# A change to a kernel

A Trainium2 kernel in Tile for eight cores. Each change is traced through the code before it is run; then its result is given, and at the end why.

## The inputs

From the reference program:

~~~python
D_MODEL = 1024
BATCH = 1
SEQ = 256
DEPTH = 2
F32 = jnp.float32
NORM_EPS = 1e-6
PLE_DIM = 256
A_HEADS = 8
A_KV_HEADS = 2
HEAD_DIM = 64
ROPE_DIM = HEAD_DIM // 4
ROPE_THETA = 500000.0
IDX_HEADS = 4
IDX_DIM = 64
TOPK_MAX = 256
Q_BLOCK = 128
LRU_WIDTH = 512
LRU_BLOCKS = 8
CONV_W = 4
LRU_C = 8.0
EVEN_IN = A_HEADS * HEAD_DIM + 2 * A_KV_HEADS * HEAD_DIM + IDX_HEADS * IDX_DIM + IDX_DIM + IDX_HEADS + 2 * LRU_WIDTH
EVEN_MIX = A_HEADS * HEAD_DIM + LRU_WIDTH
SSD_INNER = 2 * D_MODEL
SSD_HEAD_DIM = 64
SSD_HEADS = SSD_INNER // SSD_HEAD_DIM
SSD_GROUPS = 4
SSD_STATE = 128
SSD_CHUNK = 128
SSD_CONV_CH = SSD_INNER + 2 * SSD_GROUPS * SSD_STATE
ODD_IN = SSD_INNER + SSD_CONV_CH + SSD_HEADS
D_FF = 3584
N_EXPERTS = 8
TOP_K = 2
kernel_name = 'hybrid_dsa_rglru_ssd_moe_ple'
~~~

The reference program's inputs, by name, type and shape, before any split over the cores:

~~~text
x: bfloat16 [1, 256, 1024]
p: bfloat16 [2, 1, 256, 256]
e_mix_norm: bfloat16 [1024]
e_w_in: bfloat16 [1024, 2116]
e_lru_conv_w: bfloat16 [4, 512]
e_lru_conv_b: bfloat16 [512]
e_lru_wa: bfloat16 [8, 64, 64]
e_lru_ba: bfloat16 [512]
e_lru_wx: bfloat16 [8, 64, 64]
e_lru_bx: bfloat16 [512]
e_lru_lambda: bfloat16 [512]
e_w_out: bfloat16 [1024, 1024]
e_ffn_norm: bfloat16 [1024]
e_ffn_wg: bfloat16 [1024, 3584]
e_ffn_wu: bfloat16 [1024, 3584]
e_ffn_wd: bfloat16 [3584, 1024]
e_ple_proj: bfloat16 [256, 1024]
e_ple_gate_norm: bfloat16 [1024]
e_ple_gate: bfloat16 [1024, 1024]
o_mix_norm: bfloat16 [1024]
o_w_in: bfloat16 [1024, 5152]
o_conv_w: bfloat16 [4, 3072]
o_conv_b: bfloat16 [3072]
o_dt_bias: bfloat16 [32]
o_a_log: bfloat16 [32]
o_d_skip: bfloat16 [32]
o_gnorm: bfloat16 [2048]
o_w_out: bfloat16 [2048, 1024]
o_moe_norm: bfloat16 [1024]
o_router: bfloat16 [1024, 8]
o_exp_wg: bfloat16 [8, 1024, 3584]
o_exp_wu: bfloat16 [8, 1024, 3584]
o_exp_wd: bfloat16 [8, 3584, 1024]
o_ple_proj: bfloat16 [256, 1024]
o_ple_gate_norm: bfloat16 [1024]
o_ple_gate: bfloat16 [1024, 1024]
final_norm: bfloat16 [1024]
~~~

## The kernel

This version passes the check below.

~~~python
import numpy as np
import ml_dtypes
import concourse.bass as bass
from concourse import mybir
F32 = mybir.dt.float32
BF = mybir.dt.bfloat16
AF = mybir.ActivationFunctionType
OP = mybir.AluOpType
AX = mybir.AxisListType
ALL = ("core_a", "core_b", "hbm")
GROUPS = [list(range(8))]
EPS = 1e-6
DBG = None
def input_shard_spec():
    return {
        "p": (None, None, ALL, None),
        "e_lru_conv_w": (None, ALL),
        "e_lru_conv_b": (ALL,),
        "e_lru_wa": (ALL, None, None),
        "e_lru_ba": (ALL,),
        "e_lru_wx": (ALL, None, None),
        "e_lru_bx": (ALL,),
        "e_lru_lambda": (ALL,),
        "e_ffn_wg": (None, ALL),
        "e_ffn_wu": (None, ALL),
        "e_ffn_wd": (ALL, None),
        "o_dt_bias": (ALL,),
        "o_a_log": (ALL,),
        "o_d_skip": (ALL,),
        "o_exp_wg": (ALL, None, None),
        "o_exp_wu": (ALL, None, None),
        "o_exp_wd": (ALL, None, None),
    }
def _tables():
    bf = ml_dtypes.bfloat16
    i = np.arange(128)
    ident = np.eye(128, dtype=np.float32)
    perm = np.zeros((128, 128), np.float32)
    for b in (0, 64):
        for d in range(8):
            perm[b + d + 8, b + d] = -1.0
            perm[b + d, b + d + 8] = 1.0
    tri = (i[:, None] <= i[None, :]).astype(np.float32)
    ones = np.ones((128, 128), np.float32)
    negm = np.where(i[:, None] > i[None, :], -30000.0, 0.0).astype(np.float32)
    cb = np.concatenate([ident, perm, tri, ones, ones / 1024.0, ones / 512.0, negm], 1).astype(bf)
    half = 8
    inv = 500000.0 ** (-np.arange(half, dtype=np.float64) / half)
    ang = np.arange(256)[None, :] * inv[:, None]
    cos = np.ones((128, 256), np.float32)
    sin = np.zeros((128, 256), np.float32)
    for b in (0, 64):
        cos[b:b + 8] = np.cos(ang)
        cos[b + 8:b + 16] = np.cos(ang)
        sin[b:b + 8] = np.sin(ang)
        sin[b + 8:b + 16] = np.sin(ang)
    mneg = np.zeros((128, 384), np.float32)
    up = np.where(i[None, :] > i[:, None], -1e30, 0.0)
    mneg[:, 0:128] = up
    mneg[:, 256:384] = up
    cf = np.concatenate([cos, sin, mneg, perm, ident], 1).astype(np.float32)
    return cb, cf, np.eye(8, dtype=np.float32)
def kernel(tc, ins, outs):
    nc = tc.nc
    V, S, T, G, Q = nc.vector, nc.scalar, nc.tensor, nc.gpsimd, nc.sync
    pid = Q.partition_id()
    cb_np, cf_np, eye_np = _tables()
    cb_d = nc.inline_tensor(cb_np, name="tab_bf")
    cf_d = nc.inline_tensor(cf_np, name="tab_f32")
    eye_d = nc.inline_tensor(eye_np, name="tab_eye")
    import contextlib
    es = contextlib.ExitStack()
    with es:
        wp = es.enter_context(tc.sbuf_pool(name="w", bufs=1))
        cp = es.enter_context(tc.sbuf_pool(name="c", bufs=1))
        pp = es.enter_context(tc.psum_pool(name="ps", bufs=8))
        NSLOT = 14
        def ps(name="ps", dt=F32):
            t = pp.tile([128, 512] if dt == F32 else [128, 1024], dt, name=name, tag="ps")
            return t
        def slot(name):
            return wp.tile([128, 4096], BF, name=name, tag="w", bufs=NSLOT)
        def sb(shape, dt=F32, name="t", tag=None, bufs=None):
            kw = {}
            if tag:
                kw["tag"] = tag
            if bufs:
                kw["bufs"] = bufs
            return cur[-1].tile(shape, dt, name=name, **kw)
        cur = [cp]
        phase = [None]
        def open_phase(name):
            phase[0] = tc.sbuf_pool(name=name, bufs=1, reuse_waits="tile")
            cur.append(phase[0].__enter__())
        def close_phase():
            phase[0].__exit__(None, None, None)
            cur.pop()
        def per(*a, **k):
            cur.append(cp)
            t = sb(*a, **k)
            cur.pop()
            return t
        def dbg(name, ap):
            if DBG is not None:
                d = nc.dram_tensor("dbg_" + name, list(ap.shape), ap.dtype)
                DBG.append(name)
                nc.sync.dma_start(out=d[:], in_=ap)
        cb = sb([128, 896], BF, "cb")
        S.dma_start(out=cb[:], in_=cb_d[:, :])
        ident, perm, tri, ones = (cb[:, 128 * j:128 * j + 128] for j in range(4))
        triones = cb[:, 256:512]
        o1024, o512, negm = (cb[:, 128 * j:128 * j + 128] for j in (4, 5, 6))
        open_phase("phA")
        x = ins["x"][0]
        xt = sb([128, 2, 1024], BF, "xt", tag="big4", bufs=1)
        for j in range(2):
            Q.dma_start(out=xt[:, j, :], in_=x[128 * j:128 * j + 128, :])
        va = sb([128, 128], BF, "va")
        V.memset(va[:], 0.0)
        S.dma_start(out=va[0:8, :], in_=ins["e_mix_norm"][:].rearrange("(k p) -> k p", p=128))
        S.dma_start(out=va[8:12, 0:64], in_=ins["e_lru_conv_w"][:, :])
        for n, key in enumerate(("e_lru_conv_b", "e_lru_ba", "e_lru_bx", "e_lru_lambda")):
            S.dma_start(out=va[12 + n:13 + n, 0:64], in_=ins[key][:].unsqueeze(0))
        cf = sb([128, 1024], F32, "cf")
        S.dma_start(out=cf[:], in_=cf_d[:, 0:1024])
        idf = per([128, 128], F32, "idf")
        S.dma_start(out=idf[:], in_=cf_d[:, 1024:1152])
        cosT, sinT, mneg, permf, identf = cf[:, 0:256], cf[:, 256:512], cf[:, 512:896], cf[:, 896:1024], idf[:]
        ew = ins["e_w_in"].rearrange("(k p) f -> p k f", p=128)
        WC = 708
        ein = []
        for hlf in range(2):
            t = slot(f"ein{hlf}")
            t3 = t[:, 0:4 * WC].rearrange("p (k f) -> p k f", k=4)
            src = ew[:, 4 * hlf:4 * hlf + 4]
            kv = (pid // 4) * 64
            Q.dma_start(out=t3[:, :, 0:64], in_=src[:, :, bass.ds(pid * 64, 64)])
            Q.dma_start(out=t3[:, :, 64:128], in_=src[:, :, bass.ds(kv + 512, 64)])
            Q.dma_start(out=t3[:, :, 128:448], in_=src[:, :, 768:1088])
            Q.dma_start(out=t3[:, :, 448:512], in_=src[:, :, 1024:1088])
            Q.dma_start(out=t3[:, :, 512:576], in_=src[:, :, bass.ds(pid * 64 + 1604, 64)])
            Q.dma_start(out=t3[:, :, 576:640], in_=src[:, :, bass.ds(pid * 64 + 1092, 64)])
            Q.dma_start(out=t3[:, :, 640:704], in_=src[:, :, bass.ds(kv + 640, 64)])
            Q.dma_start(out=t3[:, :, 704:708], in_=src[:, :, 1088:1092])
            ein.append(t3)
        def einw(k, lo, hi):
            return ein[k // 4][:, k % 4, lo:hi]
        lruw = sb([64, 2, 64], BF, "lruw")
        S.dma_start(out=lruw[:, 0, :], in_=ins["e_lru_wa"][0])
        S.dma_start(out=lruw[:, 1, :], in_=ins["e_lru_wx"][0])
        xo = per([32, 1024], BF, "xo")
        Q.dma_start(out=xo[:], in_=x[bass.ds(pid * 32, 32), :])
        pt = per([32, 2, 256], BF, "pt")
        Q.dma_start(out=pt[:], in_=ins["p"][:, 0].rearrange("l t f -> t l f"))
        vb = per([128, 128], BF, "vb")
        V.memset(vb[:], 0.0)
        for n, key in enumerate(("e_ffn_norm", "e_ple_gate_norm", "o_mix_norm", "o_moe_norm", "o_ple_gate_norm", "final_norm")):
            Q.dma_start(out=vb[8 * n:8 * n + 8, :], in_=ins[key][:].rearrange("(k p) -> k p", p=128))
        Q.dma_start(out=vb[48:64, :], in_=ins["o_gnorm"][:].rearrange("(k p) -> k p", p=128))
        grp = (pid // 2) * 128
        Q.dma_start(out=vb[64:72, :], in_=ins["o_conv_w"][:, bass.ds(pid * 256, 256)].rearrange("k (m p) -> k m p", p=128))
        Q.dma_start(out=vb[72:76, :], in_=ins["o_conv_w"][:, bass.ds(grp + 2048, 128)])
        Q.dma_start(out=vb[76:80, :], in_=ins["o_conv_w"][:, bass.ds(grp + 2560, 128)])
        Q.dma_start(out=vb[80:82, :], in_=ins["o_conv_b"][bass.ds(pid * 256, 256)].rearrange("(m p) -> m p", p=128))
        Q.dma_start(out=vb[82:83, :], in_=ins["o_conv_b"][bass.ds(grp + 2048, 128)].unsqueeze(0))
        Q.dma_start(out=vb[83:84, :], in_=ins["o_conv_b"][bass.ds(grp + 2560, 128)].unsqueeze(0))
        for m in range(2):
            Q.dma_start(out=vb[84 + m:85 + m, :].rearrange("o (h q) -> o h q", h=2),
                        in_=ins["o_d_skip"][2 * m:2 * m + 2].unsqueeze(0).unsqueeze(2).to_broadcast([1, 2, 64]))
        dtb = per([128, 2, 4], BF, "dtb")
        Q.dma_start(out=dtb[:, 0, :], in_=ins["o_dt_bias"][:].unsqueeze(0).to_broadcast([128, 4]))
        Q.dma_start(out=dtb[:, 1, :], in_=ins["o_a_log"][:].unsqueeze(0).to_broadcast([128, 4]))
        oneh = per([128, 8], F32, "oneh")
        Q.dma_start(out=oneh[:], in_=eye_d[bass.ds(pid, 1), :].to_broadcast([128, 8]))
        rout = per([128, 8, 8], BF, "rout")
        Q.dma_start(out=rout[:], in_=ins["o_router"].rearrange("(k p) e -> p k e", p=128))
        def w3(t, k, f, parts=128):
            return t[0:parts, 0:k * f].rearrange("p (k f) -> p k f", k=k)
        eout = [w3(slot(f"eout{j}"), 4, 1024) for j in range(2)]
        for j in range(2):
            Q.dma_start(out=eout[j][0:64], in_=ins["e_w_out"][256 * j:256 * j + 256, :].rearrange("(k p) f -> p k f", p=64))
            Q.dma_start(out=eout[j][64:128], in_=ins["e_w_out"][512 + 256 * j:768 + 256 * j, :].rearrange("(k p) f -> p k f", p=64))
        fg = w3(slot("fg"), 8, 448)
        Q.dma_start(out=fg, in_=ins["e_ffn_wg"].rearrange("(k p) f -> p k f", p=128))
        fu = w3(slot("fu"), 8, 448)
        Q.dma_start(out=fu, in_=ins["e_ffn_wu"].rearrange("(k p) f -> p k f", p=128))
        fd = w3(slot("fd"), 4, 1024, 112)
        Q.dma_start(out=fd, in_=ins["e_ffn_wd"].rearrange("(k p) f -> p k f", p=112))
        prj = w3(slot("prj"), 4, 1024)
        Q.dma_start(out=prj[:, 0:2], in_=ins["e_ple_proj"].rearrange("(k p) f -> p k f", p=128))
        Q.dma_start(out=prj[:, 2:4], in_=ins["o_ple_proj"].rearrange("(k p) f -> p k f", p=128))
        def load4(name, src, n):
            r = []
            for j in range(n):
                t = w3(slot(f"{name}{j}"), 4, 1024)
                Q.dma_start(out=t, in_=src[512 * j:512 * j + 512, :].rearrange("(k p) f -> p k f", p=128))
                r.append(t)
            return r
        epg = load4("epg", ins["e_ple_gate"], 2)
        OC = 772
        oin = []
        ow = ins["o_w_in"].rearrange("(k p) f -> p k f", p=128)
        for hlf in range(2):
            t = slot(f"oin{hlf}")
            t3 = t[:, 0:4 * OC].rearrange("p (k f) -> p k f", k=4)
            src = ow[:, 4 * hlf:4 * hlf + 4]
            Q.dma_start(out=t3[:, :, 0:256], in_=src[:, :, bass.ds(pid * 256, 256)])
            Q.dma_start(out=t3[:, :, 256:512], in_=src[:, :, bass.ds(pid * 256 + 2048, 256)])
            Q.dma_start(out=t3[:, :, 512:640], in_=src[:, :, bass.ds(grp + 4096, 128)])
            Q.dma_start(out=t3[:, :, 640:768], in_=src[:, :, bass.ds(grp + 4608, 128)])
            Q.dma_start(out=t3[:, :, 768:772], in_=src[:, :, bass.ds(pid * 4 + 5120, 4)])
            oin.append(t3)
        oout = load4("oout", ins["o_w_out"], 4)
        xg_, xu_, xd_ = [], [], []
        for j in range(7):
            for lst, key in ((xg_, "o_exp_wg"), (xu_, "o_exp_wu")):
                t = w3(slot(f"{key}{j}"), 8, 512)
                Q.dma_start(out=t, in_=ins[key][0, :, 512 * j:512 * j + 512].rearrange("(k p) f -> p k f", p=128))
                lst.append(t)
        xd_ = load4("xd", ins["o_exp_wd"][0], 7)
        opg = load4("opg", ins["o_ple_gate"], 2)
        def vecT(src, n, name):
            p = ps(name + "_ps", BF)
            T.transpose(p[:, 0:128], src[:], ident)
            t = sb([128, n], F32, name)
            V.tensor_copy(t[:], p[:, 0:n])
            return t
        vaT = vecT(va, 16, "vaT")
        g_mix = vaT[:, 0:8]
        I32 = mybir.dt.int32
        MAGIC = float(0x5F3759DF)
        def rsqrt(out, v, shape, tag):
            y = out
            V.tensor_scalar(y.bitcast(I32), v.bitcast(I32), 1, None, OP.logical_shift_right)
            V.tensor_scalar(y.bitcast(I32), y.bitcast(I32), -1.0, MAGIC, OP.mult, OP.add)
            t = per(shape, F32, "nt" + tag, tag="nt" + tag, bufs=2)
            for _ in range(2):
                V.tensor_tensor(t[:], y, y, OP.mult)
                V.scalar_tensor_tensor(t[:], t[:], -0.5, v, OP.mult, OP.mult)
                V.scalar_tensor_tensor(y, t[:], 1.5, y, OP.add, OP.mult)
        hT = sb([128, 8, 256], BF, "hT")
        hlo = sb([128, 8, 256], BF, "hlo")
        for k in range(8):
            p = ps("tp", BF)
            for j in range(2):
                T.transpose(p[:, 128 * j:128 * j + 128], xt[:, j, 128 * k:128 * k + 128], ident)
            S.activation(hT[:, k, :], p[:, 0:256], AF.Copy, scale=g_mix[:, k:k + 1])
            V.scalar_tensor_tensor(hlo[:, k, :], p[:, 0:256], g_mix[:, k:k + 1], hT[:, k, :], OP.mult, OP.subtract)
        ss = sb([128, 2], F32, "ss")
        rst = sb([128, 2], F32, "rst")
        junk = sb([128, 1024], BF, "junk")
        for j in range(2):
            S.activation(junk[:], xt[:, j, :], AF.Square, accum_out=ss[:, j:j + 1])
        V.tensor_scalar(ss[:], ss[:], 1.0 / 1024, EPS, OP.mult, OP.add)
        rsqrt(rst[:], ss[:], [128, 2], "1")
        pb = ps("rbc")
        for j in range(2):
            T.matmul(pb[:, 128 * j:128 * j + 128], rst[:, j:j + 1].to_broadcast([128, 128]), identf, start=True, stop=True)
        rbc = sb([128, 256], F32, "rbc")
        S.copy(rbc[:], pb[:, 0:256])
        cosr = sb([128, 256], F32, "cosr")
        G.tensor_tensor(cosr[:], cosT, rbc[:], OP.mult)
        sinr = sb([128, 256], F32, "sinr")
        G.tensor_tensor(sinr[:], sinT, rbc[:], OP.mult)
        def proj0(lo, hi, both=False):
            p = ps("in0")
            terms = [(hT, k) for k in range(8)] + ([(hlo, k) for k in range(8)] if both else [])
            for n, (src, k) in enumerate(terms):
                T.matmul(p[0:hi - lo, 0:256], einw(k, lo, hi), src[:, k, :], start=n == 0, stop=n == len(terms) - 1)
            return p
        def rope(p, cs, sn, dt, pm):
            qb = sb([128, 256], dt, "qb", tag="qb", bufs=3)
            S.copy(qb[:], p[:, 0:256])
            pr = ps("rot")
            T.matmul(pr[:, 0:256], pm, qb[:], start=True, stop=True)
            t1 = sb([128, 256], F32, "t1", tag="t1", bufs=2)
            G.tensor_tensor(t1[:], qb[:], cs, OP.mult)
            t2 = sb([128, 256], F32, "t2", tag="t2", bufs=2)
            V.tensor_tensor(t2[:], pr[:, 0:256], sn, OP.mult)
            return t1, t2
        roped = []
        for n, (lo, hi) in enumerate(((128, 256), (256, 384), (384, 512))):
            cs, sn = (cosr[:], sinr[:]) if n == 2 else (cosT, sinT)
            t1, t2 = rope(proj0(lo, hi, True), cs, sn, F32, permf)
            r = sb([128, 256], F32, f"roped{n}")
            V.tensor_tensor(r[:], t1[:], t2[:], OP.add)
            roped.append(r)
        t1, t2 = rope(proj0(0, 128), cosr[:], sinr[:], BF, perm)
        qh = sb([64, 256], BF, "qh")
        kk = sb([64, 256], BF, "kk")
        V.tensor_tensor(qh[:], t1[0:64, :], t2[0:64, :], OP.add)
        V.tensor_tensor(kk[:], t1[64:128, :], t2[64:128, :], OP.add)
        vv = sb([128, 2, 64], BF, "vv")
        wi = sb([128, 2, 4], F32, "wi")
        for j in range(2):
            p = ps("vps")
            for k in range(8):
                T.matmul(p[:, 0:68], hT[:, k, 128 * j:128 * j + 128], einw(k, 640, 708), start=k == 0, stop=False)
            for k in range(8):
                T.matmul(p[:, 64:68], hlo[:, k, 128 * j:128 * j + 128], einw(k, 704, 708), start=False, stop=k == 7)
            S.activation(vv[:, j, :], p[:, 0:64], AF.Copy, scale=rst[:, j:j + 1])
            V.tensor_copy(wi[:, j, :], p[:, 64:68])
        score = []
        for j in range(2):
            W = 128 * (j + 1)
            moff = 0 if j == 0 else 128
            acc = sb([128, W], F32, f"score{j}")
            for h in range(4):
                b0 = 64 * (h % 2)
                p = ps("idx")
                T.matmul(p[:, 0:W], roped[h // 2][b0:b0 + 64, 128 * j:128 * j + 128], roped[2][b0:b0 + 64, 0:W], start=True, stop=True)
                r = sb([128, 256], F32, "relu", tag="relu", bufs=3)
                S.activation(r[:, 0:W], p[:, 0:W], AF.Relu)
                V.scalar_tensor_tensor(acc[:], r[:, 0:W], wi[:, j, h:h + 1], mneg[:, moff:moff + W] if h == 0 else acc[:], OP.mult, OP.add)
            score.append(acc)
            dbg(f"score{j}", acc[:])
        plru = proj0(512, 640)
        xr = sb([64, 260], F32, "xr")
        V.memset(xr[:, 0:4], 0.0)
        V.tensor_tensor(xr[:, 4:260], plru[0:64, 0:256], rbc[0:64, :], OP.mult)
        gl = sb([64, 256], F32, "gl")
        V.tensor_tensor(gl[:], plru[64:128, 0:256], rbc[64:128, :], OP.mult)
        S.activation(gl[:], gl[:], AF.Gelu_apprx_tanh)
        lr = vaT[0:64, :]
        xc = sb([64, 256], F32, "xc")
        V.tensor_scalar(xc[:], xr[:, 4:260], lr[:, 11:12], lr[:, 12:13], OP.mult, OP.add)
        for k in range(3):
            V.scalar_tensor_tensor(xc[:], xr[:, 1 + k:257 + k], lr[:, 8 + k:9 + k], xc[:], OP.mult, OP.add)
        xcb = sb([64, 256], BF, "xcb")
        G.tensor_copy(xcb[:], xc[:])
        sm = sb([64, 8], F32, "sm")
        V.tensor_scalar(sm[:, 0:2], lr[:, 13:15], 0.5, None, OP.mult)
        V.scalar_tensor_tensor(sm[:, 2:3], lr[:, 15:16], -1.0, lr[:, 15:16], OP.mult, OP.min)
        S.activation(sm[:, 3:4], sm[:, 2:3], AF.Exp)
        S.activation(sm[:, 4:5], sm[:, 3:4], AF.Ln, bias=1.0)
        V.tensor_scalar(sm[:, 5:6], lr[:, 15:16], -1.0, 0.0, OP.mult, OP.max)
        V.tensor_tensor(sm[:, 6:7], sm[:, 4:5], sm[:, 5:6], OP.add)
        V.tensor_scalar(sm[:, 6:7], sm[:, 6:7], 4.0, None, OP.mult)
        V.tensor_scalar(sm[:, 7:8], sm[:, 6:7], -1.0, None, OP.mult)
        pg = ps("lrug")
        T.matmul(pg[0:64, 0:256], lruw[:, 0, :], xcb[:], start=True, stop=True)
        T.matmul(pg[0:64, 256:512], lruw[:, 1, :], xcb[:], start=True, stop=True)
        tr = sb([64, 256], F32, "tr")
        ti = sb([64, 256], F32, "ti")
        S.activation(tr[:], pg[0:64, 0:256], AF.Tanh, bias=sm[:, 0:1], scale=0.5)
        S.activation(ti[:], pg[0:64, 256:512], AF.Tanh, bias=sm[:, 1:2], scale=0.5)
        aa = sb([64, 256], F32, "aa")
        S.activation(aa[:], tr[:], AF.Exp, bias=sm[:, 7:8], scale=sm[:, 7:8])
        ta = sb([64, 256], F32, "ta")
        S.activation(ta[:], tr[:], AF.Tanh, bias=sm[:, 6:7], scale=sm[:, 6:7])
        a2 = sb([64, 256], F32, "a2")
        G.tensor_tensor(a2[:], aa[:], aa[:], OP.mult)
        V.scalar_tensor_tensor(a2[:], a2[:], 1.0, ta[:], OP.add, OP.mult)
        S.activation(a2[:], a2[:], AF.Sqrt, scale=0.25)
        V.scalar_tensor_tensor(ti[:], ti[:], 1.0, xc[:], OP.add, OP.mult)
        G.tensor_tensor(a2[:], a2[:], ti[:], OP.mult)
        hs = sb([64, 256], F32, "hs")
        V.tensor_tensor_scan(hs[:], aa[:], a2[:], 0.0, OP.mult, OP.add)
        mix = per([128, 256], BF, "mix")
        V.tensor_tensor(mix[64:128, :], hs[:], gl[:], OP.mult)
        oT = ps("oT")
        for j in range(2):
            W = 128 * (j + 1)
            moff = 0 if j == 0 else 128
            acc = score[j]
            m8 = sb([128, 8], F32, "m8", tag="m8", bufs=2)
            for r in range(8):
                V.max(m8[:], acc[:])
                V.match_replace(acc[:], m8[:], acc[:], -3e38)
            V.tensor_scalar(acc[:], acc[:], -2e38, -1e30, OP.is_gt, OP.mult)
            G.tensor_tensor(acc[:], acc[:], mneg[:, moff:moff + W], OP.add)
            pl = ps("lg")
            T.matmul(pl[:, 0:W], qh[0:64, 128 * j:128 * j + 128], kk[:, 0:W], start=True, stop=True)
            lg = sb([128, 256], F32, "lgs", tag="lgs", bufs=2)
            V.scalar_tensor_tensor(lg[:, 0:W], pl[:, 0:W], 0.125, acc[:], OP.mult, OP.add)
            st = sb([128, 4], F32, "st", tag="st", bufs=2)
            V.reduce_max(st[:, 0:1], lg[:, 0:W], axis=AX.X)
            V.tensor_scalar(st[:, 1:2], st[:, 0:1], -1.0, None, OP.mult)
            pe = sb([128, 256], BF, "pe", tag="pe", bufs=2)
            S.activation(pe[:, 0:W], lg[:, 0:W], AF.Exp, bias=st[:, 1:2], accum_out=st[:, 2:3])
            V.reciprocal(st[:, 3:4], st[:, 2:3])
            V.tensor_scalar(pe[:, 0:W], pe[:, 0:W], st[:, 3:4], None, OP.mult)
            ptp = ps("pT", BF)
            for i in range(j + 1):
                T.transpose(ptp[:, 128 * i:128 * i + 128], pe[:, 128 * i:128 * i + 128], ident)
            pT = sb([128, 256], BF, "pTs", tag="pTs", bufs=2)
            S.copy(pT[:, 0:W], ptp[:, 0:W])
            for i in range(j + 1):
                T.matmul(oT[0:64, 128 * j:128 * j + 128], vv[:, i, :], pT[:, 128 * i:128 * i + 128], start=i == 0, stop=i == j)
        V.tensor_copy(mix[0:64, :], oT[0:64, 0:256])
        dbg("mix", mix[:])
        close_phase()
        def xchg(out_t, in_ap, **pat):
            with tc.collective(replica_groups=GROUPS, shared_outs=[out_t[:]], sems=1) as cc:
                (recv,) = cc.sems
                inc = cc.remote_dma_broadcast_einops(out_t[:], in_ap, remote_sem=recv, **pat)
                cc.wait_inc(recv, inc, acquire=[out_t[:]])
        def a2a(out_t, in_t):
            xchg(out_t, in_t[:], rearrange="R p S f -> S p R f")
        def ag(out_t, in_ap):
            xchg(out_t, in_ap, repeat="R p f -> S p R f")
        vbT = vecT(vb, 86, "vbT")
        g_ffn, g_eple, g_omix, g_moe, g_ople, g_fin = (vbT[:, 8 * n:8 * n + 8] for n in range(6))
        g_gn = vbT[:, 48:64]
        dg = sb([128, 16, 128], BF, "dg")
        for i in range(4):
            for k in range(4):
                col = 64 + 2 * k + i if i < 2 else 72 + 4 * (i - 2) + k
                G.tensor_scalar(dg[:, 4 * i + k, :], ident, vbT[:, col:col + 1], None, OP.mult)
        dtf = sb([128, 2, 4], F32, "dtf")
        V.tensor_copy(dtf[:], dtb[:])
        aneg = sb([128, 4], F32, "aneg")
        S.activation(aneg[:], dtf[:, 1, :], AF.Exp)
        V.tensor_scalar(aneg[:], aneg[:], -1.0, None, OP.mult)
        h = sb([128, 8, 32], F32, "h0", tag="h", bufs=2)
        p = ps("xoT", BF)
        for k in range(8):
            T.transpose(p[:, 32 * k:32 * k + 32], xo[:, 128 * k:128 * k + 128], ident[0:32, 0:32])
        V.tensor_copy(h[:], p[:, 0:256].rearrange("p (k t) -> p k t", k=8))
        pT2 = sb([128, 4, 32], BF, "pT2")
        p = ps("ppT", BF)
        for n in range(4):
            T.transpose(p[:, 32 * n:32 * n + 32], pt[:, n // 2, 128 * (n % 2):128 * (n % 2) + 128], ident[0:32, 0:32])
        V.tensor_copy(pT2[:], p[:, 0:128].rearrange("p (k t) -> p k t", k=4))
        emb = sb([128, 2, 256], F32, "emb")
        for l in range(2):
            p = ps("emb")
            for m in range(8):
                for k in range(2):
                    T.matmul(p[:, 32 * m:32 * m + 32], prj[:, 2 * l + k, 128 * m:128 * m + 128], pT2[:, 2 * l + k, :], start=k == 0, stop=k == 1)
            V.tensor_scalar(emb[:, l, :], p[:, 0:256], 0.5, None, OP.mult)
        def f2(ap):
            return ap.rearrange("p k t -> p (k t)")
        def bc_tok(ap, n=8):
            return ap.unsqueeze(1).to_broadcast([128, n, 32])
        def bc_feat(ap, n=8):
            return ap.unsqueeze(2).to_broadcast([128, n, 32])
        def norm32(hh, gcol, out3):
            sq = sb([128, 8, 32], BF, "sq", tag="sq", bufs=2)
            S.activation(sq[:], hh[:], AF.Square)
            p = ps("nss")
            for k in range(8):
                T.matmul(p[:, 0:32], o1024, sq[:, k, :], start=k == 0, stop=k == 7)
            hg = sb([128, 8, 32], F32, "hg", tag="hg", bufs=2)
            V.tensor_tensor(hg[:], hh[:], bc_feat(gcol), OP.mult)
            rs = sb([128, 32], F32, "rs", tag="rs", bufs=2)
            vs = sb([128, 32], F32, "vs", tag="vs", bufs=2)
            V.tensor_scalar(vs[:], p[:, 0:32], EPS, None, OP.add)
            rsqrt(rs[:], vs[:], [128, 32], "32")
            V.tensor_tensor(out3, hg[:], bc_tok(rs[:]), OP.mult)
        def tok_mm(p, wget, act, nk):
            for m in range(8):
                for k in range(nk):
                    T.matmul(p[:, 32 * m:32 * m + 32], wget(k, m), act(k), start=k == 0, stop=k == nk - 1)
        def ple(hh, gcol, wt, l):
            hn = sb([128, 8, 32], BF, "hnp", tag="hnp", bufs=2)
            norm32(hh, gcol, hn[:])
            p = ps("pleg")
            tok_mm(p, lambda k, m: wt[k // 4][:, k % 4, 128 * m:128 * m + 128], lambda k: hn[:, k, :], 8)
            th = sb([128, 256], F32, "th", tag="th", bufs=1)
            S.activation(th[:], p[:, 0:256], AF.Tanh, scale=0.5)
            V.scalar_tensor_tensor(th[:], th[:], 1.0, emb[:, l, :], OP.add, OP.mult)
            h2 = sb([128, 8, 32], F32, "hple", tag="h", bufs=2)
            V.tensor_tensor(f2(h2[:]), f2(hh[:]), th[:], OP.add)
            return h2
        def addres(hh, p, name):
            h2 = sb([128, 8, 32], F32, name, tag="h", bufs=2)
            V.tensor_tensor(f2(h2[:]), f2(hh[:]), p, OP.add)
            return h2
        def mk(name):
            return sb([128, 8, 256], BF, name, tag="exch", bufs=3)
        mixr = sb([128, 8, 32], BF, "mixr")
        a2a(mixr, mix[:].rearrange("p (s t) -> p s t", s=8))
        p = ps("wout")
        tok_mm(p, lambda k, m: eout[k // 4][:, k % 4, 128 * m:128 * m + 128], lambda k: mixr[:, k, :], 8)
        h = addres(h, p[:, 0:256], "h1")
        dbg("h1", h[:])
        def gather_norm(hh, gcol, name):
            hn = sb([128, 8, 32], BF, name + "_s", tag="hns", bufs=2)
            norm32(hh, gcol, hn[:])
            ev = mk(name)
            ag(ev, f2(hn[:]))
            return ev[:].rearrange("p r (k t) -> p r k t", k=8)
        he = gather_norm(h, g_ffn, "he_ffn")
        act = sb([112, 4, 256], BF, "actf")
        def glu(dst, wgf, wuf, src, M):
            p = ps("gu")
            for half, wf in ((0, wgf), (1, wuf)):
                for k in range(8):
                    T.matmul(p[0:M, 256 * half:256 * half + 256].rearrange("p (r t) -> p r t", r=8), wf(k), src[:, :, k, :], start=k == 0, stop=k == 7)
            sg = sb([128, 256], F32, "sg", tag="sg", bufs=3)
            S.activation(sg[0:M, :], p[0:M, 0:256], AF.Silu)
            V.tensor_tensor(dst, sg[0:M, :], p[0:M, 256:512], OP.mult)
        for m in range(4):
            glu(act[:, m, :], lambda k: fg[:, k, 112 * m:112 * m + 112], lambda k: fu[:, k, 112 * m:112 * m + 112], he, 112)
        def reduce_exch(hh, name, nk, wget, actk, evac):
            send = mk(name + "_s")
            s4 = send[:].rearrange("p s (k t) -> p s k t", k=8)
            for m in range(8):
                p = ps("dn")
                for k in range(nk):
                    T.matmul(p[:, 0:256], wget(k, m), actk(k), start=k == 0, stop=k == nk - 1)
                evac(m, s4[:, :, m, :], p[:, 0:256].rearrange("p (s t) -> p s t", s=8))
            rc = mk(name + "_r")
            a2a(rc, send)
            p = ps("sum")
            for r in range(8):
                T.matmul(p[:, 0:256], ident, rc[:, r, :], start=r == 0, stop=r == 7)
            return addres(hh, p[:, 0:256], name)
        def ev_copy(m, dst, src):
            if m % 2:
                V.tensor_copy(dst, src)
            else:
                S.copy(dst, src)
        h = reduce_exch(h, "h2", 4, lambda k, m: fd[:, k, 128 * m:128 * m + 128], lambda k: act[:, k, :], ev_copy)
        dbg("h2", h[:])
        h = ple(h, g_eple, epg, 0)
        dbg("h3", h[:])
        open_phase("phB")
        he = gather_norm(h, g_omix, "he_ssd")
        def oinw(k, lo, hi):
            return oin[k // 4][:, k % 4, lo:hi]
        def proj1(lo, hi):
            p = ps("in1")
            for k in range(8):
                T.matmul(p[:, 0:256].rearrange("p (r t) -> p r t", r=8), oinw(k, lo, hi), he[:, :, k, :], start=k == 0, stop=k == 7)
            return p
        def small_proj(wf, M, name):
            pa = ps(name + "a")
            for k in range(8):
                T.matmul(pa[0:M, 0:256].rearrange("p (r t) -> p r t", r=8), wf(k), he[:, :, k, :], start=k == 0, stop=k == 7)
            sa = sb([M, 256], F32, name + "s")
            V.tensor_copy(sa[:], pa[0:M, 0:256])
            pb = ps(name + "b")
            for j in range(2):
                T.transpose(pb[:, M * j:M * j + M], sa[:, 128 * j:128 * j + 128], identf[0:M, 0:M])
            return pb
        pdt = small_proj(lambda k: oinw(k, 768, 772), 4, "dt")
        dtv = sb([128, 8], F32, "dtv")
        V.tensor_tensor(dtv[:].rearrange("p (j h) -> p j h", j=2), pdt[:, 0:8].rearrange("p (j h) -> p j h", j=2),
                        dtf[:, 0, :].unsqueeze(1).to_broadcast([128, 2, 4]), OP.add)
        dta = sb([128, 8], F32, "dta")
        V.scalar_tensor_tensor(dta[:], dtv[:], -1.0, dtv[:], OP.mult, OP.min)
        S.activation(dta[:], dta[:], AF.Exp)
        S.activation(dta[:], dta[:], AF.Ln, bias=1.0)
        V.scalar_tensor_tensor(dtv[:], dtv[:], 0.0, dta[:], OP.max, OP.add)
        da = sb([128, 8], F32, "da")
        V.tensor_tensor(da[:].rearrange("p (j h) -> p j h", j=2), dtv[:].rearrange("p (j h) -> p j h", j=2),
                        aneg[:].unsqueeze(1).to_broadcast([128, 2, 4]), OP.mult)
        dahi = sb([128, 8], BF, "dahi")
        V.tensor_copy(dahi[:], da[:])
        dalo = sb([128, 8], BF, "dalo")
        V.tensor_tensor(dalo[:], da[:], dahi[:], OP.subtract)
        hl = (dahi, dalo)
        pc = ps("cumt")
        for n, d in enumerate(hl):
            T.matmul(pc[:, 0:4], tri, d[:, 0:4], start=n == 0, stop=n == 1)
        for n, d in enumerate(hl):
            T.matmul(pc[:, 4:8], ones, d[:, 0:4], start=n == 0, stop=False)
            T.matmul(pc[:, 4:8], tri, d[:, 4:8], start=False, stop=n == 1)
        ncum = sb([128, 8], F32, "ncum")
        V.tensor_scalar(ncum[:], pc[:, 0:8], -1.0, None, OP.mult)
        xp = sb([128, 4, 260], BF, "xp")
        V.memset(xp[:, :, 0:4], 0.0)
        xs = sb([128, 4, 256], BF, "xs")
        for i in (2, 3, 0, 1):
            p = proj1(256 + 128 * i, 384 + 128 * i)
            V.tensor_copy(xp[:, i, 4:260], p[:, 0:256])
            pv = ps("conv")
            for k in range(4):
                T.matmul(pv[:, 0:256], dg[:, 4 * i + k, :], xp[:, i, 1 + k:257 + k], start=k == 0, stop=k == 3)
            S.activation(xs[:, i, :], pv[:, 0:256], AF.Silu, bias=vbT[:, 80 + i:81 + i])
        sz = sb([128, 2, 256], F32, "sz")
        for m in range(2):
            p = proj1(128 * m, 128 * m + 128)
            S.activation(sz[:, m, :], p[:, 0:256], AF.Silu)
        pcb = ps("cb")
        T.matmul(pcb[:, 0:256], xs[:, 2, 0:128], xs[:, 3, :], start=True, stop=True)
        T.matmul(pcb[:, 256:384], xs[:, 2, 128:256], xs[:, 3, 128:256], start=True, stop=True)
        cbs = sb([128, 384], BF, "cbs")
        V.tensor_copy(cbs[:], pcb[:, 0:384])
        pxt = ps("xT", BF)
        for j in range(2):
            for m in range(2):
                T.transpose(pxt[:, 256 * j + 128 * m:256 * j + 128 * m + 128], xs[:, m, 128 * j:128 * j + 128], ident)
        xdt = sb([128, 2, 256], BF, "xdt")
        for j in range(2):
            V.tensor_tensor(xdt[:, j, :].rearrange("p (h q) -> p h q", h=4), pxt[:, 256 * j:256 * j + 256].rearrange("p (h q) -> p h q", h=4),
                            dtv[:, 4 * j:4 * j + 4].unsqueeze(2).to_broadcast([128, 4, 64]), OP.mult)
        ysend = sb([128, 8, 64], BF, "ysend")
        ys4 = ysend[:].rearrange("p s (m t) -> p s m t", m=2)
        for m in range(2):
            py = ps("y")
            for hh in range(2):
                hd = 2 * m + hh
                pe_ = ps("E")
                bcs = [[d[:, 4 * j + hd:4 * j + hd + 1].to_broadcast([128, 128]) for d in hl] for j in range(2)]
                T.matmul(pe_[:, 0:256], bcs[0][0], triones, start=True, stop=False)
                T.matmul(pe_[:, 0:256], bcs[0][1], triones, start=False, stop=False)
                T.matmul(pe_[:, 128:256], bcs[1][0], tri, start=False, stop=False)
                T.matmul(pe_[:, 128:256], bcs[1][1], tri, start=False, stop=False)
                T.matmul(pe_[:, 0:128], ident, negm, start=False, stop=True)
                T.matmul(pe_[:, 256:384], bcs[0][0], ones, start=True, stop=False)
                T.matmul(pe_[:, 256:384], bcs[0][1], ones, start=False, stop=False)
                T.matmul(pe_[:, 256:384], bcs[1][0], tri, start=False, stop=False)
                T.matmul(pe_[:, 256:384], bcs[1][1], tri, start=False, stop=False)
                T.matmul(pe_[:, 256:384], ident, negm, start=False, stop=True)
                ee = sb([128, 384], BF, "ee", tag="ee", bufs=2)
                S.activation(ee[:, 0:256], pe_[:, 0:256], AF.Exp, bias=ncum[:, hd:hd + 1])
                S.activation(ee[:, 256:384], pe_[:, 256:384], AF.Exp, bias=ncum[:, 4 + hd:5 + hd])
                V.tensor_tensor(ee[:], ee[:], cbs[:], OP.mult)
                o = py[64 * hh:64 * hh + 64, :]
                T.matmul(o[:, 0:256], xdt[:, 0, 64 * hd:64 * hd + 64], ee[:, 0:256], start=True, stop=False)
                T.matmul(o[:, 128:256], xdt[:, 1, 64 * hd:64 * hd + 64], ee[:, 256:384], start=False, stop=True)
            y1 = sb([128, 256], F32, "y1", tag="y1", bufs=2)
            V.scalar_tensor_tensor(y1[:], xs[:, m, :], vbT[:, 84 + m:85 + m], py[:, 0:256], OP.mult, OP.add)
            V.tensor_tensor(ys4[:, :, m, :], y1[:].rearrange("p (s t) -> p s t", s=8), sz[:, m, :].rearrange("p (s t) -> p s t", s=8), OP.mult)
        dbg("y", ysend[:])
        yr = sb([128, 8, 64], BF, "yr")
        a2a(yr, ysend)
        y16 = yr[:].rearrange("p r (m t) -> p (r m) t", m=2)
        sqy = sb([128, 16, 32], BF, "sqy")
        S.activation(sqy[:], y16, AF.Square)
        p = ps("gss")
        for g in range(4):
            for k in range(4):
                T.matmul(p[:, 32 * g:32 * g + 32], o512, sqy[:, 4 * g + k, :], start=k == 0, stop=k == 3)
        yg = sb([128, 16, 32], F32, "yg")
        V.tensor_tensor(yg[:], y16, bc_feat(g_gn, 16), OP.mult)
        rg = sb([128, 128], F32, "rg")
        vg = sb([128, 128], F32, "vg")
        V.tensor_scalar(vg[:], p[:, 0:128], EPS, None, OP.add)
        rsqrt(rg[:], vg[:], [128, 128], "128")
        yn = sb([128, 16, 32], BF, "yn")
        V.tensor_tensor(yn[:].rearrange("p (g k) t -> p g k t", g=4), yg[:].rearrange("p (g k) t -> p g k t", g=4),
                        rg[:].rearrange("p (g t) -> p g t", g=4).unsqueeze(2).to_broadcast([128, 4, 4, 32]), OP.mult)
        close_phase()
        p = ps("wout1")
        tok_mm(p, lambda k, m: oout[k // 4][:, k % 4, 128 * m:128 * m + 128], lambda k: yn[:, k, :], 16)
        h = addres(h, p[:, 0:256], "h4")
        dbg("h4", h[:])
        open_phase("phC")
        he = gather_norm(h, g_moe, "he_moe")
        prt = small_proj(lambda k: rout[:, k, :], 8, "rt")
        gown = sb([128, 2], F32, "gown")
        for j in range(2):
            lgt = sb([128, 8], F32, "lgt", tag="lgt", bufs=2)
            V.tensor_copy(lgt[:], prt[:, 8 * j:8 * j + 8])
            mx = sb([128, 8], F32, "mx", tag="mx", bufs=2)
            V.max(mx[:], lgt[:])
            nm = sb([128, 4], F32, "nm", tag="nm", bufs=2)
            V.tensor_scalar(nm[:, 0:1], mx[:, 0:1], -1.0, None, OP.mult)
            S.activation(nm[:, 1:2], mx[:, 1:2], AF.Exp, bias=nm[:, 0:1])
            V.tensor_scalar(nm[:, 2:3], nm[:, 1:2], 1.0, None, OP.add)
            V.reciprocal(nm[:, 3:4], nm[:, 2:3])
            ex = sb([128, 8], F32, "ex", tag="ex", bufs=2)
            S.activation(ex[:], lgt[:], AF.Exp, bias=nm[:, 0:1])
            V.scalar_tensor_tensor(ex[:], lgt[:], mx[:, 1:2], ex[:], OP.is_ge, OP.mult)
            V.tensor_tensor(ex[:], ex[:], oneh[:], OP.mult)
            V.reduce_sum(gown[:, j:j + 1], ex[:], axis=AX.X)
            V.tensor_tensor(gown[:, j:j + 1], gown[:, j:j + 1], nm[:, 3:4], OP.mult)
        pgb = ps("gbc")
        for j in range(2):
            T.matmul(pgb[:, 128 * j:128 * j + 128], gown[:, j:j + 1].to_broadcast([128, 128]), identf, start=True, stop=True)
        gbc = sb([128, 256], F32, "gbc")
        V.tensor_copy(gbc[:], pgb[:, 0:256])
        dbg("gbc", gbc[:])
        actm = sb([128, 28, 256], BF, "actm", tag="actm")
        for m in range(28):
            c = 128 * (m % 4)
            glu(actm[:, m, :], lambda k: xg_[m // 4][:, k, c:c + 128], lambda k: xu_[m // 4][:, k, c:c + 128], he, 128)
        def ev_gate(m, dst, src):
            V.tensor_tensor(dst, src, gbc[:].rearrange("p (s t) -> p s t", s=8), OP.mult)
        h = reduce_exch(h, "h5", 28, lambda k, m: xd_[k // 4][:, k % 4, 128 * m:128 * m + 128], lambda k: actm[:, k, :], ev_gate)
        dbg("h5", h[:])
        h = ple(h, g_ople, opg, 1)
        dbg("h6", h[:])
        ho = sb([128, 8, 32], BF, "ho")
        norm32(h, g_fin, ho[:])
        p = ps("oTp", BF)
        for k in range(8):
            T.transpose(p[0:32, 128 * k:128 * k + 128], ho[:, k, :], ident)
        ot = sb([32, 1024], BF, "ot")
        V.tensor_copy(ot[:], p[0:32, :])
        oall = sb([32, 8, 1024], BF, "oall", tag="actm")
        ag(oall, ot[:])
        Q.dma_start(out=outs[0][0].rearrange("(r t) d -> t r d", t=32), in_=oall[:])
        close_phase()
~~~

## The check

Each version is built for the chip and then run in the instruction-level simulator with its race detector on. The run must end, and the outputs must be finite and agree with the reference within bounds. A version can fail by a data race, a semaphore race, a deadlock, NaN or inf, wrong values, a read of memory that it has not written, or a refusal by the build. The simulator fills memory that was never written with NaN and refuses most reads of bytes that still belong to an earlier tile. Tile gives a tile its slot at its first write; tiles of one tag take their slots in the order in which the code first writes them, while other ready work may be reordered; a deadlock over slots is found when the kernel is built.

## Change 1, to the kernel above

~~~diff
--- before.py
+++ after.py
@@ -11,6 +11,7 @@
 GROUPS = [list(range(8))]
 EPS = 1e-6
 DBG = None
+CAP = 96
 def input_shard_spec():
     return {
         "p": (None, None, ALL, None),
@@ -58,7 +59,8 @@
     up = np.where(i[None, :] > i[:, None], -1e30, 0.0)
     mneg[:, 0:128] = up
     mneg[:, 256:384] = up
-    cf = np.concatenate([cos, sin, mneg, perm, ident], 1).astype(np.float32)
+    iot = np.tile(np.arange(256, dtype=np.float32), (128, 1))
+    cf = np.concatenate([cos, sin, mneg, perm, ident, iot, np.ones((128, 8), np.float32)], 1).astype(np.float32)
     return cb, cf, np.eye(8, dtype=np.float32)
 def kernel(tc, ins, outs):
     nc = tc.nc
@@ -123,9 +125,10 @@
             S.dma_start(out=va[12 + n:13 + n, 0:64], in_=ins[key][:].unsqueeze(0))
         cf = sb([128, 1024], F32, "cf")
         S.dma_start(out=cf[:], in_=cf_d[:, 0:1024])
-        idf = per([128, 128], F32, "idf")
-        S.dma_start(out=idf[:], in_=cf_d[:, 1024:1152])
-        cosT, sinT, mneg, permf, identf = cf[:, 0:256], cf[:, 256:512], cf[:, 512:896], cf[:, 896:1024], idf[:]
+        idf = per([128, 392], F32, "idf")
+        S.dma_start(out=idf[:], in_=cf_d[:, 1024:1416])
+        cosT, sinT, mneg, permf, identf = cf[:, 0:256], cf[:, 256:512], cf[:, 512:896], cf[:, 896:1024], idf[:, 0:128]
+        iota, ones1 = idf[:, 128:384], idf[:, 384:392]
         ew = ins["e_w_in"].rearrange("(k p) f -> p k f", p=128)
         WC = 708
         ein = []
@@ -468,7 +471,7 @@
             V.tensor_tensor(f2(h2[:]), f2(hh[:]), p, OP.add)
             return h2
         def mk(name):
-            return sb([128, 8, 256], BF, name, tag="exch", bufs=3)
+            return per([128, 8, 256], BF, name, tag="exch", bufs=3)
         mixr = sb([128, 8, 32], BF, "mixr")
         a2a(mixr, mix[:].rearrange("p (s t) -> p s t", s=8))
         p = ps("wout")
@@ -501,6 +504,8 @@
                 for k in range(nk):
                     T.matmul(p[:, 0:256], wget(k, m), actk(k), start=k == 0, stop=k == nk - 1)
                 evac(m, s4[:, :, m, :], p[:, 0:256].rearrange("p (s t) -> p s t", s=8))
+            return finish_exch(hh, name, send)
+        def finish_exch(hh, name, send):
             rc = mk(name + "_r")
             a2a(rc, send)
             p = ps("sum")
@@ -640,38 +645,139 @@
         h = addres(h, p[:, 0:256], "h4")
         dbg("h4", h[:])
         open_phase("phC")
-        he = gather_norm(h, g_moe, "he_moe")
-        prt = small_proj(lambda k: rout[:, k, :], 8, "rt")
-        gown = sb([128, 2], F32, "gown")
-        for j in range(2):
-            lgt = sb([128, 8], F32, "lgt", tag="lgt", bufs=2)
-            V.tensor_copy(lgt[:], prt[:, 8 * j:8 * j + 8])
-            mx = sb([128, 8], F32, "mx", tag="mx", bufs=2)
-            V.max(mx[:], lgt[:])
-            nm = sb([128, 4], F32, "nm", tag="nm", bufs=2)
-            V.tensor_scalar(nm[:, 0:1], mx[:, 0:1], -1.0, None, OP.mult)
-            S.activation(nm[:, 1:2], mx[:, 1:2], AF.Exp, bias=nm[:, 0:1])
-            V.tensor_scalar(nm[:, 2:3], nm[:, 1:2], 1.0, None, OP.add)
-            V.reciprocal(nm[:, 3:4], nm[:, 2:3])
-            ex = sb([128, 8], F32, "ex", tag="ex", bufs=2)
-            S.activation(ex[:], lgt[:], AF.Exp, bias=nm[:, 0:1])
-            V.scalar_tensor_tensor(ex[:], lgt[:], mx[:, 1:2], ex[:], OP.is_ge, OP.mult)
-            V.tensor_tensor(ex[:], ex[:], oneh[:], OP.mult)
-            V.reduce_sum(gown[:, j:j + 1], ex[:], axis=AX.X)
-            V.tensor_tensor(gown[:, j:j + 1], gown[:, j:j + 1], nm[:, 3:4], OP.mult)
-        pgb = ps("gbc")
-        for j in range(2):
-            T.matmul(pgb[:, 128 * j:128 * j + 128], gown[:, j:j + 1].to_broadcast([128, 128]), identf, start=True, stop=True)
-        gbc = sb([128, 256], F32, "gbc")
-        V.tensor_copy(gbc[:], pgb[:, 0:256])
-        dbg("gbc", gbc[:])
-        actm = sb([128, 28, 256], BF, "actm", tag="actm")
-        for m in range(28):
-            c = 128 * (m % 4)
-            glu(actm[:, m, :], lambda k: xg_[m // 4][:, k, c:c + 128], lambda k: xu_[m // 4][:, k, c:c + 128], he, 128)
-        def ev_gate(m, dst, src):
-            V.tensor_tensor(dst, src, gbc[:].rearrange("p (s t) -> p s t", s=8), OP.mult)
-        h = reduce_exch(h, "h5", 28, lambda k, m: xd_[k // 4][:, k % 4, 128 * m:128 * m + 128], lambda k: actm[:, k, :], ev_gate)
+        hn = sb([128, 8, 32], BF, "hn_moe")
+        norm32(h, g_moe, hn[:])
+        prt = ps("rt")
+        for k in range(8):
+            T.matmul(prt[0:32, 0:8], hn[:, k, :], rout[:, k, :], start=k == 0, stop=k == 7)
+        ptk = ps("htok", BF)
+        for k in range(8):
+            T.transpose(ptk[0:32, 128 * k:128 * k + 128], hn[:, k, :], ident)
+        pay = sb([32, 520], F32, "pay")
+        S.copy(pay[:, 0:512].bitcast(BF), ptk[0:32, :])
+        mx = sb([32, 8], F32, "mx")
+        lgt = sb([32, 8], F32, "lgt")
+        V.tensor_copy(lgt[:], prt[0:32, 0:8])
+        V.max(mx[:], lgt[:])
+        nm = sb([32, 4], F32, "nm")
+        V.tensor_scalar(nm[:, 0:1], mx[:, 0:1], -1.0, None, OP.mult)
+        ex = sb([32, 8], F32, "ex")
+        S.activation(nm[:, 1:2], mx[:, 1:2], AF.Exp, bias=nm[:, 0:1])
+        S.activation(ex[:], lgt[:], AF.Exp, bias=nm[:, 0:1])
+        V.tensor_scalar(nm[:, 2:3], nm[:, 1:2], 1.0, None, OP.add)
+        V.reciprocal(nm[:, 3:4], nm[:, 2:3])
+        V.scalar_tensor_tensor(ex[:], lgt[:], mx[:, 1:2], ex[:], OP.is_ge, OP.mult)
+        V.tensor_scalar(pay[:, 512:520], ex[:], nm[:, 3:4], None, OP.mult)
+        evf = sb([128, 8, 520], F32, "ev", tag="big16")
+        ag(evf[0:32], pay[:])
+        ev = evf[0:32, :, 0:512].bitcast(BF)
+        gs8 = sb([32, 8, 8], F32, "gs8")
+        V.tensor_tensor(gs8[:], evf[0:32, :, 512:520], oneh[0:32].unsqueeze(1).to_broadcast([32, 8, 8]), OP.mult)
+        gsel = sb([32, 8], F32, "gsel")
+        V.reduce_sum(gsel[:], gs8[:], axis=AX.X)
+        msk = sb([32, 8], BF, "msk")
+        V.tensor_scalar(msk[:], gsel[:], 0.0, None, OP.is_gt)
+        pcn = ps("cnt")
+        T.matmul(pcn[0:32, 0:8], tri[0:32, 0:32], msk[:], start=True, stop=True)
+        T.matmul(pcn[0:32, 8:16], ones[0:32, 0:32], msk[:], start=True, stop=True)
+        cn = sb([32, 16], F32, "cn")
+        V.tensor_copy(cn[:], pcn[0:32, 0:16])
+        off = sb([32, 8], F32, "off")
+        V.tensor_tensor_scan(off[:], ones1[0:32, 0:8], cn[:, 8:16], 0.0, OP.mult, OP.add)
+        pos = sb([32, 8], F32, "pos")
+        V.tensor_tensor(pos[:], off[:], cn[:, 8:16], OP.subtract)
+        V.tensor_tensor(pos[:], pos[:], cn[:, 0:8], OP.add)
+        V.tensor_tensor(pos[:], pos[:], msk[:], OP.mult)
+        V.tensor_scalar(pos[:], pos[:], -1.0, None, OP.add)
+        cnti = sb([1, 1], I32, "cnti")
+        V.tensor_copy(cnti[:], off[0:1, 7:8])
+        def dispatch(s0, n):
+            P = sb([32, 8, n], BF, "P", tag=f"P{n}")
+            V.tensor_tensor(P[:], iota[0:32, s0:s0 + n].unsqueeze(1).to_broadcast([32, 8, n]),
+                            pos[:].unsqueeze(2).to_broadcast([32, 8, n]), OP.is_equal)
+            hg = sb([128, 8, n], BF, "hg", tag=f"hgx{n}")
+            per_bank = 4 if n <= 128 else 2
+            for q in range(8 // per_bank):
+                p = ps("gath")
+                for kk_ in range(per_bank):
+                    k = per_bank * q + kk_
+                    for r in range(8):
+                        T.matmul(p[:, n * kk_:n * kk_ + n], ev[:, r, 128 * k:128 * k + 128], P[:, r, :], start=r == 0, stop=r == 7)
+                (S.copy if q % 2 else V.tensor_copy)(hg[:, per_bank * q:per_bank * q + per_bank, :].rearrange("p k n -> p (k n)"), p[:, 0:per_bank * n])
+            V.tensor_tensor(P[:], P[:], gsel[:].unsqueeze(2).to_broadcast([32, 8, n]), OP.mult)
+            pts = []
+            for c0 in range(0, n, 128):
+                m = min(128, n - c0)
+                p = ps("PT", BF)
+                for r in range(8):
+                    T.transpose(p[0:m, 32 * r:32 * r + 32], P[:, r, c0:c0 + m], ident[0:32, 0:32])
+                pt_ = sb([m, 256], BF, "PTs", tag=f"PTs{n}_{c0}")
+                V.tensor_copy(pt_[:], p[0:m, 0:256])
+                pts.append(pt_)
+            return hg, pts
+        def expert(hg, n, wg, wu, wd, tg):
+            if tg == "a":
+                actm = sb([128, 28, n], BF, "actm")
+            else:
+                actm = evf[:].rearrange("p r f -> p (r f)").bitcast(BF)[:, 0:28 * n].rearrange("p (m n) -> p m n", m=28)
+            for m in range(28):
+                c = 128 * (m % 4)
+                p = ps("gu")
+                for half, wl in ((0, wg), (1, wu)):
+                    w = wl(m // 4)
+                    for k in range(8):
+                        T.matmul(p[:, 256 * half:256 * half + n], w[:, k, c:c + 128], hg[:, k, :], start=k == 0, stop=k == 7)
+                sg = sb([128, 256], F32, "sg", tag="sg", bufs=3)
+                S.activation(sg[:, 0:n], p[:, 0:n], AF.Silu)
+                V.tensor_tensor(actm[:, m, :], sg[:, 0:n], p[:, 256:256 + n], OP.mult)
+            ys = []
+            for c0 in range(0, n, 128):
+                ys.append(sb([min(128, n - c0), 1024], BF, "ysl", tag=f"ysl{tg}{c0}"))
+            acc = [[ps("dn") for f in range(2)] for _ in ys]
+            for k in range(28):
+                w = wd(k // 4)
+                for b_, c0 in enumerate(range(0, n, 128)):
+                    m = min(128, n - c0)
+                    for f in range(2):
+                        T.matmul(acc[b_][f][0:m, :], actm[:, k, c0:c0 + m], w[:, k % 4, 512 * f:512 * f + 512], start=k == 0, stop=k == 27)
+            for b_, y_ in enumerate(ys):
+                m = y_.shape[0]
+                V.tensor_copy(y_[:, 0:512], acc[b_][0][0:m, :])
+                S.copy(y_[:, 512:1024], acc[b_][1][0:m, :])
+            return ys
+        def scatter(ys, pts, send):
+            s4 = send[:].rearrange("p s (k t) -> p s k t", k=8)
+            for m in range(8):
+                p = ps("sc")
+                for n, (y_, pt_) in enumerate(zip(ys, pts)):
+                    T.matmul(p[:, 0:256], y_[:, 128 * m:128 * m + 128], pt_[:], start=n == 0, stop=n == len(ys) - 1)
+                ev_copy(m, s4[:, :, m, :], p[:, 0:256].rearrange("p (s t) -> p s t", s=8))
+        hg0, pt0 = dispatch(0, CAP)
+        cnt = nc.values_load(cnti[0:1, 0:1], min_val=0, max_val=256)
+        ys0 = expert(hg0, CAP, lambda j: xg_[j], lambda j: xu_[j], lambda j: xd_[j], "a")
+        send = mk("h5_s")
+        scatter(ys0, pt0, send)
+        with tc.If(cnt > CAP, preferred_fallthrough_block=False):
+            hg1, pt1 = dispatch(CAP, 256 - CAP)
+            nxt = [0]
+            def again(key):
+                got = {}
+                def f(j):
+                    if j not in got:
+                        t = nxt[0] % 7
+                        nxt[0] += 1
+                        if key == "o_exp_wd":
+                            t = xd_[t]
+                            Q.dma_start(out=t, in_=ins[key][0, 512 * j:512 * j + 512, :].rearrange("(k p) f -> p k f", p=128))
+                        else:
+                            t = xd_[t].rearrange("p k f -> p (k f)").rearrange("p (k f) -> p k f", k=8)
+                            Q.dma_start(out=t, in_=ins[key][0, :, 512 * j:512 * j + 512].rearrange("(k p) f -> p k f", p=128))
+                        got[j] = t
+                    return got[j]
+                return f
+            ys1 = expert(hg1, 256 - CAP, again("o_exp_wg"), again("o_exp_wu"), again("o_exp_wd"), "b")
+            scatter(ys0 + ys1, pt0 + pt1, send)
+        h = finish_exch(h, "h5", send)
         dbg("h5", h[:])
         h = ple(h, g_ople, opg, 1)
         dbg("h6", h[:])
@@ -682,7 +788,7 @@
             T.transpose(p[0:32, 128 * k:128 * k + 128], ho[:, k, :], ident)
         ot = sb([32, 1024], BF, "ot")
         V.tensor_copy(ot[:], p[0:32, :])
-        oall = sb([32, 8, 1024], BF, "oall", tag="actm")
+        oall = sb([32, 8, 1024], BF, "oall", tag="big16")
         ag(oall, ot[:])
         Q.dma_start(out=outs[0][0].rearrange("(r t) d -> t r d", t=32), in_=oall[:])
         close_phase()
~~~

### Trace

1. Hunks in order.
- `CAP = 96`: a constant.
- `_tables`: `cf` gains a 256-column iota and 8 columns of ones.
- `idf`: [128,392] F32, with new views `iota` and `ones1`; `identf` becomes a slice.
- `mk`: tag `exch` (3 buffers) always comes from pool `cp`.
- `finish_exch`: split out of `reduce_exch`.
- phC body: local norm and routing, payload `pay` [32,520], gathered `evf` (tag `big16`), slot positions, `dispatch`/`expert`/`scatter`, and a `tc.If` for more than 96 tokens that reloads weights into the `xd_` slots.
- `oall`: tag `big16`.

2. Table columns: 256+256+384+128+128 = 1152, plus 256+8 = 1416. `cf_d[:, 1024:1416]` is 392 wide. It splits into 0:128 identity, 128:384 iota and 384:392 ones. The names match the bytes, and the DMA fills all of them.

3. Does `exch` still rotate properly in one pool? First writes in order: he_ffn slot 0, h2_s 1, h2_r 2, he_ssd 0, h5_s 1, h5_r 2. he_ssd waits for the FFN matmuls on he_ffn, which end before it. h5_s waits for the h2 send, and h5_r for the `sum` matmuls. All earlier users are finished stages, so no cycle forms. phB and phC no longer hold their own copies.

4. Space, since phC gains several tiles. Bytes per partition:
- Pool `w`: 14 × 8192 = 114688.
- `cp`: cb 1792, idf 1568, xo 2048, pt 1024, vb 256, dtb/oneh/rout 192, nt 1344, mix 512, vbT 352, dg 4096, dtf/aneg 64, h 2048, pT2 256, emb 2048, sq 1024, hg 2048, rs/vs 512, mixr 512, hns 1024, exch 12288, actf 2048, sg 3072, hnp 1024, th 1024; sum 42176.
- phC: hn_moe 512, sq/hg/rs/vs 3584, pay 2080, small tiles about 608, evf 16640, P and hgx for 96 3072, for 160 5120, PTs 1536, actm 5376, sg 3072, ysl 6144, h 2048, hnp/th 2048, ho 512, ot 2048; sum 54400.
Total 211264. The Trainium skill (SBUF page) gives 224 KiB less 16 KiB of scratch, about 208 KiB. It fits by about 1,500 bytes.

5. Payload. `ptk` holds 8 transposes of [128,32], filling [32,1024] bf16, one bank. `S.copy` writes `pay[:, 0:512].bitcast(BF)`, 1024 bf16. Columns 512:520 are written by the gate `tensor_scalar`. All 520 are therefore written before `ag`. Viewed as F32, a pair of finite bf16 values keeps the upper one's exponent, so it is finite.

6. `ag(evf[0:32], pay[:])` uses "R p f -> S p R f": destination [32,8,520], and `evf[:, r]` holds tokens 32r..32r+31. Reads touch only partitions 0:32. Partitions 32:128 are unwritten here; is anything reading them? `ev`, `gs8` and the gather all slice 0:32. The only full view is the "b" `actm`, which is written before it is read.

7. Positions. `tri[k,m]` is 1 for k<=m, so `cn[:, 0:8]` is the inclusive count within a rank and `cn[:, 8:16]` the rank total. The two matmul groups share a bank in sequence on disjoint columns; the second start clears bits, not the finished data. The scan computes `1*state + total`, an inclusive prefix. `pos = off - total + inc`, masked, minus 1: -1 for unselected tokens, 0-based otherwise. For totals 10, 7, the first selected token of rank 1 gets 17-7+1-1 = 10, correct. `off[0:1,7:8]` is the full count, converted to I32.

8. `dispatch(0,96)`: P is [32,8,96]. Bank columns 96×4 = 384; q is 0 and 1. Each group of r=0..7 closes before the next opens. For n=160, 2×160 = 320, q 0..3. The iota slice 96:256 is in range. Feature 128k+p of `ev` is `hn[p,k,t]`, so `hg` is correct. Unused slots give zero columns. P is then scaled in place after the gather matmuls, an access dependency that Tile tracks. The transposes put gated P at column 32r+t, m = 96, or 128 then 32.

9. `expert`, first run: halves at columns 0 and 256, width 96. `xg_[m//4][:, k, c:c+128]` is as before. m=0 uses c=0, m=14 uses c=256 of slot 3, m=27 uses c=384 of slot 6. The two `dn` banks stay open over k=0..27, alone in their banks. For n=160 there are four banks, first written in creation order at k=0, within 8 slots. No other PSUM tile is needed meanwhile, so no slot cycle.

10. `scatter`: contraction over slots, y [96,128] against pt [96,256]. The output column is 32s+t, which fits `s4[:, :, m, :]`. In the If the sum runs over 96+128+32 slots and rewrites all of `send`. `pt0` and `ys0` have distinct tags from the second pass (`PTs96_0`, `ysla0` against `PTs160_*`, `yslb*`), so they are still alive.

11. Weight reloads: wg j takes load 2j, wu 2j+1, modulo 7. j=0: slots 0,1; j=3: 6,0; j=6: 5,6. The seventh load later overwrites a slot whose four m-iterations have already been written in the code, and Tile adds the read-before-write wait. wd then takes loads 14..20, slots 0..6. Could `opg` be overwritten? It occupies two other slots: indices 30..36 are `xd`, 37 and 38 `opg`, live at the same time. The first pass is the last reader of the original `xd_` data.

12. The "b" activations alias `evf`: 28×160 = 4480 bf16 of 8320. `dispatch(96,160)` reads `ev` earlier in the same block, and dependency tracking covers the reuse. `oall` (16384 bytes) then takes the `big16` slot after `evf`'s last access, inside the 16640.

13. Could cores that take the If and cores that skip it get out of step? No collective lies inside it; `finish_exch` runs on every core, and a slow core only delays peers. `send` is complete on both paths. How the branch balances its semaphores is Tile's work; those lines are not shown.

14. Operands: GpSimd gets no new compute instruction. VectorE instructions have at most one PSUM input, and the SBUF pairs start at partition 0. PSUM writes of bf16 come only from PE transposes, with even counts. No illegal operand appears.

15. No fault followed from the printed lines. The riskiest access is the reuse of `evf` as the overflow activations, closed by `hg1, pt1 = dispatch(...)` standing before `expert(hg1, ...)`. The remaining doubts are the margin of about 1,500 bytes and the branch machinery. The forecast is a pass.

Verdict before the run: it passes the check (chance of passing: 72 in 100).

### Result

The version passed the check.

## Why change 1 passed

A near version deadlocked:

~~~text
concourse.bass_interp.DeadlockException: Deadlock detected!
Tile actm_2421 (needed by I-2443, InstTensorTensor from kernel.py::728) is waiting for a slot of tag 'big16' of pool 'phC' (bufs=1); all of that tag's slots are held by ev_1553.
Tile sg_2501 (needed by I-2502, InstActivation from kernel.py::727) is waiting for a slot of tag 'sg' (without tag= or offset=, a tile's tag is its name) of pool 'phC' (bufs=3); all of that tag's slots are held by sg_2441, sg_2461, sg_2481.
[cut]
~~~

From that version to this one (the hunks that bear on the fault; 2 others are left out):

~~~diff
--- before.py
+++ after.py
@@ -668,9 +668,10 @@
         V.reciprocal(nm[:, 3:4], nm[:, 2:3])
         V.scalar_tensor_tensor(ex[:], lgt[:], mx[:, 1:2], ex[:], OP.is_ge, OP.mult)
-        V.tensor_scalar(pay[:, 1024:1040].bitcast(F32), ex[:], nm[:, 3:4], None, OP.mult)
-        ev = sb([32, 8, 1040], BF, "ev", tag="big16")
-        ag(ev, pay[:])
+        V.tensor_scalar(pay[:, 512:520], ex[:], nm[:, 3:4], None, OP.mult)
+        evf = sb([128, 8, 520], F32, "ev", tag="big16")
+        ag(evf[0:32], pay[:])
+        ev = evf[0:32, :, 0:512].bitcast(BF)
         gs8 = sb([32, 8, 8], F32, "gs8")
-        V.tensor_tensor(gs8[:], ev[:, :, 1024:1040].bitcast(F32), oneh[0:32].unsqueeze(1).to_broadcast([32, 8, 8]), OP.mult)
+        V.tensor_tensor(gs8[:], evf[0:32, :, 512:520], oneh[0:32].unsqueeze(1).to_broadcast([32, 8, 8]), OP.mult)
         gsel = sb([32, 8], F32, "gsel")
         V.reduce_sum(gsel[:], gs8[:], axis=AX.X)
@@ -716,5 +717,8 @@
             return hg, pts
         def expert(hg, n, wg, wu, wd, tg):
-            actm = sb([128, 28, n], BF, "actm", tag="actm" if tg == "a" else "big16")
+            if tg == "a":
+                actm = sb([128, 28, n], BF, "actm")
+            else:
+                actm = evf[:].rearrange("p r f -> p (r f)").bitcast(BF)[:, 0:28 * n].rearrange("p (m n) -> p m n", m=28)
             for m in range(28):
                 c = 128 * (m % 4)
~~~

The easiest break is the overflow arm's activation buffer. `evf` takes the only `big16` slot of `phC` before `tc.If(cnt > CAP, ...)`, and the arm itself still reads it in `dispatch(CAP, 256 - CAP)`.

The near version asked for a new tile there: `tag="actm" if tg == "a" else "big16"`. The build reported `actm_2421` waiting for `big16` while `ev_1553` held it. The `sg` line is likely the consequence: `sg_2441`, `sg_2461` and `sg_2481` are held because the multiplies that read them into `actm_2421` cannot be scheduled.

No reader of `ev` in the code needs `actm_2421`, so the cycle is not one of data. Likely a tile taken before the If, with accessors inside it, gives back its slot only after the join, since the arm is scheduled as one unit. The message shows the slot held; it does not state that rule.

The passing version asks for no slot: `actm = evf[:].rearrange(...)` is a view. `evf = sb([128, 8, 520], F32, ...)` gives it 128 partitions and 8320 bf16 each, against 28 × 160 = 4480. The gather matmuls precede the multiplies in the code, so tracked dependencies order read before overwrite. `oall` asks for `big16` only after the join.

On a chip. No chip run of this version is shown, and a pass in the simulator leaves that open.

The trace in hindsight. Step 12 carried most of it: the arm's activations are a view of `evf`, 4480 of 8320 bf16, written after the gather reads. Step 15 named the same reuse as riskiest. Both closed it as a data hazard only; neither asked why a fresh `big16` tile in the arm could not get a slot, so the reason is partial.

The recount gives 42176 for `cp`, 54400 for `phC`, 211264 in total and about 1,500 bytes spare; indices 30 to 36 for `xd` and 37, 38 for `opg` also hold.

Step 13 left the branch's semaphores to unprinted Tile code. The result settles the space margin and the build of the branch; whether the run took the arm is not shown.

To carry over. When code inside a Tile If needs a large buffer, check whether it requests a slot of a bufs=1 tag held by a tile written before the If and still read inside it; a view of that tile, written after its last read, requests none.
